# A change to a kernel

A Trainium2 kernel in raw Bass. Each change is traced through the code before it is run; then its result is given, and at the end why.

## The inputs

From the reference program:

~~~python
D_MODEL = 1024
BATCH = 1
SEQ = 512
DEPTH = 2
CHUNK = 64
Q_BLOCK = 128
N_MEM = 256
EPS = 1e-6
DA_HEADS = 4
DA_DIM = 64
DA_VDIM = 2 * DA_DIM
SB_HEADS = 4
SB_DIM = 64
MLA_HEADS = 4
MLA_NOPE = 64
MLA_ROPE = 32
MLA_V = 64
MLA_Q_RANK = 256
MLA_KV_RANK = 128
ROPE_THETA = 10000.0
NUM_BUCKETS = 32
MAX_DISTANCE = 128
MEM_HEADS = 4
MEM_DIM = 64
D_FF = 4 * D_MODEL
MIX_WIDTH = DA_HEADS * DA_VDIM + SB_HEADS * SB_DIM + MLA_HEADS * MLA_V
IN_SIZES = (DA_HEADS * 2 * DA_DIM, DA_HEADS * 2 * DA_DIM, DA_HEADS * DA_VDIM,
            SB_HEADS * SB_DIM, SB_HEADS * SB_DIM, SB_HEADS * SB_DIM,
            MLA_Q_RANK, MLA_KV_RANK, MLA_ROPE)
IN_COLS = sum(IN_SIZES)
HEAD_DIM = 64
N_MIXERS = 2
A_Q_HEADS = 16
A_KV_HEADS = 4
A_HALF_WINDOW = 128
B_GROUPS = ((128, 1), (512, 4), (2048, 16))
B_Q_HEADS = 8
B_KV_HEADS = 2
D_FF_2 = -(-8 * D_MODEL // (3 * 256)) * 256
A_QKV = (A_Q_HEADS + 2 * A_KV_HEADS) * HEAD_DIM
A_OUT = A_Q_HEADS * HEAD_DIM
N_B_LAYERS = DEPTH // 2
def setup_inputs(seed=0):
    out = dict(first_inputs(seed))
    for name, value in second_inputs(seed + 1).items():
        if name != "x":
            out[name + "_2"] = value
    return out
def setup_inputs(seed=0):
    import zlib
    import numpy as np
    out = dict(_drawn_inputs(seed))
    spreads = {}
    factors = {'mix_norm_g': 3.663,
     'da_q_norm_g': 8.0,
     'da_k_norm_g': 8.0,
     'da_subln_g': 8.0,
     'sb_out_g': 7.999,
     'mla_cq_norm_g': 8.0,
     'mla_ckv_norm_g': 6.316,
     'mla_q_norm_g': 8.0,
     'mla_k_norm_g': 8.0,
     'mla_out_g': 8.0,
     'memx_norm_g': 8.0,
     'mem_norm_g': 8.0,
     'mem_q_norm_g': 8.0,
     'mem_k_norm_g': 8.0,
     'ffn_norm_g': 3.57,
     'norm_mix_2': 6.577,
     'norm_ffn_2': 3.848,
     'a_sink_2': 8.0}
    for name, (base, spread) in spreads.items():
        noise = np.random.default_rng([zlib.crc32(name.encode()), seed]).standard_normal(out[name].shape)
        drawn = base * np.exp(spread * noise) if base else spread * noise
        out[name] = jnp.asarray(drawn.astype(out[name].dtype))
    for name, factor in factors.items():
        out[name] = (out[name] * factor).astype(out[name].dtype)
    return out
~~~

## The kernel

This version passes the check below. Parts that the changes do not touch are left out, as marked.

~~~python
import math
from contextlib import ExitStack
import numpy as np
import concourse.bass as bass
from concourse import mybir
F32 = mybir.dt.float32
F32R = mybir.dt.float32r
ACT = mybir.ActivationFunctionType
ALU = mybir.AluOpType
AX = mybir.AxisListType
P = 128
D = 1024
S = 512
KT = D // P
QT = S // P
# ... lines 16 to 21 left out
HD = 64
# ... lines 23 to 28 left out
FF_CHUNKS = D_FF // 256
# ... lines 30 to 40 left out
PN_LAYER = PN_FF + 2 * FF_CHUNKS
# ... lines 42 to 44 left out
G_IN, G_UQ, G_OUT, G_MQ, G_MO, G_FF = 3, 25, 32, 40, 42, 50
G_LAYER = G_FF + 2 * FF_CHUNKS
G_A = LAYERS * G_LAYER
G_B = G_A + 28 + 4 * FF2_CHUNKS
F_MIX = 25
F_LAYER = F_MIX + 8 * FF_CHUNKS
# ... lines 51 to 53 left out
ST_LAYER = 2
# ... lines 55 to 62 left out
BANKS = 4
SLOTS = 3
C_ID, C_ONE, C_NTRI, C_NONE, C_SBM, C_SBN, C_RECT = [P * i for i in range(7)]
C_EPS = C_RECT + P
# ... lines 67 to 173 left out
        self.left_act = sem("left_act")
        self.left_dve = sem("left_dve")
        self.g_tile = sem("g_tile")
        self.g_evac = sem("g_evac")
        self.f_tile = sem("f_tile")
# ... lines 179 to 207 left out
        self.bias = sem("wa_bias")
# ... lines 209 to 223 left out
        self.kv_ss = sem("mx_kv_ss")
        self.kv_rt = sem("mx_kv_rt")
        self.kv_r = sem("mx_kv_r")
# ... lines 227 to 285 left out
        self.dg = sem("me_dg")
# ... lines 287 to 293 left out
        self.hi = sem("raw_hi")
        self.lo = sem("raw_lo")
# ... lines 296 to 315 left out
        self.dg = sem(kind + "_dg")
# ... lines 317 to 324 left out
def build(nc, t, out):
    with ExitStack() as ctx:
# ... lines 327 to 332 left out
        HF = nc.alloc_sbuf_tensor_at("HF", [P, 2 * KT, S], F32, offset=h_at)
# ... lines 334 to 337 left out
        PROJ = sb("PROJ", [P, 18, S])
        PROJR = nc.alloc_sbuf_tensor_at("PROJR", [P, 18, S], F32R, offset=proj_at)
# ... lines 340 to 350 left out
        ATTR = nc.alloc_sbuf_tensor_at("ATTR", [P, 2560], F32R, offset=att_at)
        PTS = sb("PTS", [P, 2, S])
        SQ = sb("SQ", [P, 2, S])
        rs_at = nc.sbuf_base
        RS = sb("RS", [P, 2, S])
# ... lines 356 to 361 left out
        C = sb("C", [P, C_ALL])
# ... lines 363 to 366 left out
        SM = sb("SM", [P, 54])
# ... lines 368 to 373 left out
        PS = ctx.enter_context(nc.psum_tensor("PS", [P, 8, S], F32))
# ... lines 375 to 379 left out
        da = Attention(sem, "da", 0, split=False)
        mix = Mix(sem)
# ... lines 382 to 385 left out
        ident, ones = C[:, C_ID:C_ID + P], C[:, C_ONE:C_ONE + P]
# ... lines 387 to 389 left out
        eps = C[:, C_EPS:C_EPS + 1]
# ... lines 391 to 393 left out
        q_nope, q_rope, k_rope = PROJ[:, 4:6, :], PROJ[:, 6, :], PROJ[:, 7, :]
# ... lines 395 to 397 left out
        cq_lo = ATTR[:, 1536:2560].rearrange("p (t n) -> p t n", t=2)
        sq_kv = RS[:, 1, :]
        sq_cq = SQ
        sq_ya = PROJ[:, 4, :], PROJ[:, 5, :], PROJ[:, 6, :], HF[:, 7, :]
        sq_ml = [PTS[:, 0, :], PTS[:, 1, :]] + [HF[:, 13, :], HF[:, 14, :], HF[:, 15, :], HF[:, 5, :]]
        kv_root = SM[:, 0:QT]
# ... lines 404 to 423 left out
        TN_YA, TN_ML, TN_YB, TN_YC = range(4)
        TN_SQ = (0, 4, 9, 11, 12, 13)
        fed_bank = lambda n: 5 if n in (21, 22) else 6 + n % 2
# ... lines 427 to 530 left out
        def enter(eng, k):
            eng.wait_ge(s.left_pe, k)
            eng.wait_ge(s.left_act, k)
            eng.wait_ge(s.left_dve, k)
            apart(eng)
        @block.sync
        def _(sp):
# ... lines 538 to 610 left out
            def swiglu(l, first):
                def up(b, at, f0):
                    panel(b, at, KT, 256, t["ffn_w_in_2"][l, :, bass.ds(f0, 256)])
                b0 = first % 2
                for j in range(2):
                    up((b0 + j) % 2, first + j, j * D_FF2)
                with sp.Fori(0, (FF2_CHUNKS - 1) // 2) as c2:
                    for e in range(2):
                        at = c2 * 6 + (first + 2 + 3 * e)
                        for j in range(2):
                            up((b0 + e + j) % 2, at + j, c2 * 512 + ((e + 1) * 256 + j * D_FF2))
# ... lines 622 to 630 left out
            for x, pair in enumerate(DIL_PANELS):
                b, at = (PN_B + x) % 2, PN_B + x
                if pair is None:
# ... lines 634 to 654 left out
        def _(pool):
# ... lines 656 to 683 left out
                pool.tensor_scalar(y, y, gain, 1.0, ALU.mult, ALU.mult).then_inc(s.m_hi, 1)
                pool.wait_ge(s.m_hi, KT + 2 * i + 2)
                pool.tensor_tensor(mem_half(1, 1, i), y, mem_half(1, 0, i).bitcast(F32), ALU.subtract).then_inc(s.m_lo, 1)
            for L in range(LAYERS):
                pb = L * PN_LAYER
                for n in range(PN_IN + 8):
                    split(pb + n)
                for n in range(PN_IN + 8, PN_OUT):
# ... lines 692 to 698 stand in the diff
                for x, y in enumerate((q_rope, k_rope)):
                    pool.wait_ge(s.f_tile, L * F_LAYER + 5 + x + 1)
                    pool.tensor_tensor(y, y, cos, ALU.mult).then_inc(mix.cos, 1)
                for n in range(PN_OUT + 1, PN_LAYER):
                    split(pb + n)
                    i = (n - PN_FF) // 2 - 1
                    if L == 0 and (n - PN_FF) % 2 and 0 <= i < KT:
# ... lines 706 to 709 left out
            for h in range(A_Q):
                pool.tensor_scalar(win_bias(h), near, nsl_a[:, h, :], None, ALU.mult).then_inc(wa.bias, 1)
# ... lines 712 to 725 left out
        def _(pe):
# ... lines 727 to 729 left out
            def panel_t(b, at, tiles, g, bank0=0, n=S, tile_sem=None, evac=None, act=None, between=None):
                tile_sem, evac = tile_sem or s.g_tile, evac or s.g_evac
                act = act or (lambda k, lo: (Hl if lo else Hh)[:, k, 0:n])
                begin(at)
                first = True
                for j, (ks, m) in enumerate(tiles):
                    bank = PS[0:m, bank0 + j % BANKS, 0:n]
                    pe.wait_ge(evac, g + (j + 1))
                    for i, (col, k) in enumerate(ks):
                        end = i == len(ks) - 1
# ... lines 740 to 781 left out
            def fill_s(bank, toks, n, ks, w, act_k, tokens, begun):
                for q, i in enumerate(toks):
                    o = PS[:, bank, q * n:q * n + n]
                    for c, k in enumerate(ks):
                        hi, lo = tokens(Hh, act_k(k), i), tokens(Hl, act_k(k), i)
                        whi, wlo = w(WH, k), w(WL, k)
                        oo = o if len(whi.shape) == 2 else o.rearrange("p (h c) -> p h c", h=whi.shape[1])
                        ins = mm(oo, lo, whi, start=c == 0, stop=False)
                        if begun and q == 0 and c == 0:
# ... lines 791 to 853 left out
            def transpose_p(a, at, u, kts):
                pe.wait_ge(a.dg, at)
# ... lines 856 to 913 left out
            for L in range(LAYERS):
                pb, gb, st, nb, nn = L * PN_LAYER, L * G_LAYER, L * ST_LAYER, L * 8, L * 2
# ... lines 916 to 919 left out
                pe.wait_ge(s.g_evac, gb + 3)
                for i in range(MT):
                    for k in range(KT):
                        hi, lo = (mem_half(L, x, k)[:, P * i:P * i + P] for x in range(2))
# ... lines 924 to 940 left out
                pe.wait_ge(s.g_evac, BANKS + gb + G_IN)
                panel_t(1, pb + (PN_IN + 1), two_tiles(), g + 2, 2)
                pe.wait_ge(me.k_r, L + 1)
                for j in range(2):
                    for c in range(MT):
                        for hh in range(2):
                            a = 32 * c + 2 * j + hh
                            ins = mm(PS[HD * hh:HD * hh + HD, 7, 256 * j + P * c:256 * j + P * c + P],
                                     ident[0:HD, a:a + 1].to_broadcast([HD, HD]), memk_root, start=True, stop=True)
# ... lines 950 to 952 left out
                head_sums(da, L * 8, 0, 1)
# ... lines 954 to 960 left out
                head_sums(da, L * 8, 1, 1)
                values(0, 1)
                pe.wait_ge(s.hri, L + 1)
                head_spread(da, 0, range(4, 8))
                begin(pb + (PN_IN + 5))
                values(1, 0)
                pe.wait_ge(da.qk, L * 8 + 4)
                head_spread(da, 1, range(4, 8))
                values(1, 1)
                def dense_steps():
# ... lines 971 to 990 left out
                    for i in range(QT):
# ... lines 992 to 994 left out
                        for k in range(KT):
                            hi, lo, c = plain_tokens(Hh, k, i), plain_tokens(Hl, k, i), slice(k * 256, k * 256 + 256)
                            ins = mm(bank, lo, WH[0][:, c], start=k == 0, stop=False)
                            if i == 0 and k == 0:
                                ins.then_inc(s.panels_begun, 1)
                            mm(bank, hi, WL[0][:, c], start=False, stop=False)
                            ins = mm(bank, hi, WH[0][:, c], start=False, stop=k == KT - 1)
# ... lines 1002 to 1004 left out
                def scores(u):
                    h, i = divmod(u, QT)
                    n = causal(i)
                    if u == 0:
                        pe.wait_ge(da.qk, L * 8 + 8)
                    if u < 2:
                        pe.wait_ge(s.g_evac, BANKS + g + 11 + u)
                    if u >= 2:
                        pe.wait_ge(da.dg, L * 16 + u - 1)
                    for m in range(2):
                        r = slice(HD * m, HD * m + HD)
                        mm(PS[:, 2 * m + u % 2, 0:n], PROJ[r, h, P * i:P * i + P], PROJ[r, DA_HEADS + h, 0:n],
                           start=True, stop=True).then_inc(da.s, 1)
                def pt(u):
                    i = u % QT
                    pe.wait_ge(da.dg, L * 16 + u + 1)
                    if u:
                        pe.wait_ge(da.pc, L * 16 + u)
                    for c in range(i + 1):
                        p0 = S * (u % SLOTS) + c * P
                        ins = pe.transpose(PS[:, 4, c * P:c * P + P], ATT[:, p0:p0 + P], ident)
                    ins.then_inc(da.pt, 1)
                def pv(u):
                    h, i = divmod(u, QT)
                    pe.wait_ge(da.pc, L * 16 + (u + 1))
                    if i == 0 and h:
                        pe.wait_ge(da.y, L * DA_HEADS + h)
                    for c in range(i + 1):
                        ins = mm(PS[:, 5, P * i:P * i + P], dav[:, c, h * P:h * P + P], PTS[:, u % 2, c * P:c * P + P],
                                 start=c == 0, stop=c == i)
                    if i == QT - 1:
                        ins.then_inc(da.o, 1)
                b = (pb + PN_UQ) % 2
                fb, tn, gu = L * F_LAYER, L * 5, gb + G_UQ
                def token_sums(n, bank, parts, more=False):
                    for x, (sel, sq) in enumerate(parts):
                        pe.wait_ge(mix.sq, L * 13 + TN_SQ[n] + min(x + 1, TN_SQ[n + 1] - TN_SQ[n]))
# ... lines 1042 to 1060 stand in the diff
                    if u == 0:
                        pe.wait_ge(da.qk, L * 8 + 7)
                        next(dense)
                    if u < n_units:
                        scores(u)
                    for x in steps[1 if u == 0 else 0:len(steps) // 2]:
                        next(dense)
                    if u >= 2:
                        pt(u - 2)
                    if u == n_units:
                        begin(pb + PN_UQ)
                    if u >= n_units:
                        up_query(u - n_units)
                    for x in steps[len(steps) // 2:]:
# ... lines 1075 to 1083 stand in the diff
                    pe.wait_ge(s.f_evac, fb + n + (4 if n == 22 else 3))
                    return PS[:, fed_bank(n), :]
                def token_spread(bank, n, row, wide=HD):
                    for c in range(QT):
                        for x in range(P // wide):
                            a = 32 * c + row + x
# ... lines 1090 to 1112 stand in the diff
                token_spread(feed(4), TN_YA, 6, P)
                def sb_scores(tp):
                    it = L * 2 + tp
                    order = (0, 2), (1, 0), (0, 0), (1, 1), (0, 1), (1, 2), (0, 3), (1, 3)
                    for x, (hh, j) in enumerate(order):
                        r = slice(HD * hh, HD * hh + HD)
                        if x == 5:
# ... lines 1120 to 1157 left out
                def out_steps():
                    for i in range(KT):
# ... lines 1160 to 1163 left out
                        bank = feed(OUT_FEED[i])
                        for k in range(4):
# ... lines 1166 to 1172 left out
                            if k == 3:
                                ins.then_inc(s.f_tile, 1)
# ... lines 1175 to 1179 left out
                pe.wait_ge(s.g_evac, gu + 7 + BANKS)
                pe.wait_ge(mix.rt, tn + TN_YA + 1)
# ... lines 1182 to 1184 left out
                token_sums(TN_ML, 5, [(sums_lhs(0, False), sq_ml[0]), (sums_lhs(1, False), sq_ml[1]), (quart(0), sq_ml[2]),
                                      (quart(1), sq_ml[3]), (sums_lhs(2, False), sq_ml[4]), (sums_lhs(3, False), sq_ml[5]),
                                      (C[:, C_CQ:C_CQ + 32], sq_cq[:, 0, :]), (C[:, C_CQ:C_CQ + 32], sq_cq[:, 1, :])]).then_inc(mix.ss, 1)
                for x, y in enumerate((q_rope, k_rope)):
                    mm(feed(5 + x), ROT[:, :], y, start=True, stop=True).then_inc(s.f_tile, 1)
# ... lines 1190 to 1196 left out
                pe.wait_ge(mix.r, tn + TN_ML + 1)
                for x in range(4):
                    token_spread(feed(11 + x), TN_ML, 2 * x)
                for x in range(2):
                    token_spread(feed(15 + x), TN_ML, 4 * x, MLA_ROPE)
# ... lines 1202 to 1257 left out
                for u in range(2 * QT):
                    if u + 2 < 2 * QT:
                        scores(u + 2)
                    if u in (2, 3):
                        pe.wait_ge(mix.r, tn + TN_YB + 1)
# ... lines 1263 to 1270 left out
                begun = []
# ... lines 1272 to 1289 left out
                pe.wait_ge(mix.r, tn + TN_YC + 1)
# ... lines 1291 to 1293 left out
                pe.wait_ge(mix.rt, tn + TN_YC + 1)
                for k in (4, 5):
                    output(4, k)
                pe.wait_ge(mix.r, tn + TN_YC + 2)
# ... lines 1298 to 1399 left out
                def up(c):
                    hidden_t(1, pb + 2 * c + PN_FF - 1, 2 * (c % 2), s.ulo, L * 32 + c * 2 - 2,
                             (lambda: norm_spread(nn + 1)) if c == 1 else None)
# ... lines 1403 to 1457 left out
            def swiglu(first, g0, f0, u0, norm, between=None):
                b0 = first % 2
                def up(c, e, b, at):
                    hidden_t(b, at, 0, s.r32, c * 2 + (u0 - 66))
                    hidden_t((b + 1) % 2, at + 1, 2, s.ulo, c * 2 + u0)
# ... lines 1463 to 1606 left out
            def dense_steps():
                b = (PN_B + 4) % 2
                begin(PN_B + 4)
                for x in range(4):
# ... lines 1611 to 1613 left out
                    for k in range(KT):
                        hi, lo, c = plain_tokens(Hh, k, x), plain_tokens(Hl, k, x), slice(k * 256, k * 256 + 256)
# ... lines 1616 to 1792 left out
            for i in range(QT - 1):
                pe.transpose(PS[:, 4 + i, 3 * P:S], PROJ[:, KT - 1, P * i:P * i + P], ident).then_inc(s.f_tile, 1)
# ... lines 1795 to 1797 left out
            ins.then_inc(s.f_tile, 1)
        @block.scalar
        def _(act):
# ... lines 1801 to 1808 left out
            def norm_root(b, sums=7):
                act.wait_ge(s.nsum, b + KT)
                f(RS[:, 0, 0:P], PS[:, sums, 0:P], ACT.Sqrt, scale=1.0 / D, bias=eps).then_inc(s.nrs, 1)
# ... lines 1812 to 1818 left out
            def norm_roots(b, tiles, src, width):
# ... lines 1820 to 1822 left out
                f(RS[:, 0, 0:P], PS[:, 7, 0:P], ACT.Sqrt, scale=1.0 / width, bias=eps).then_inc(s.nrs, 1)
            def norm_high(b, tiles, dst=0, shift=None, order=lambda x: x):
                for i in range(tiles):
# ... lines 1826 to 1828 left out
                    else:
                        f(Hh[:, dst + i, :], order(h32[:, i % 3, :]), ACT.Identity, bias=shift(i)).then_inc(s.nhi, 1)
# ... lines 1831 to 1844 left out
            def head_roots(a, stage, tiles, width=HD):
                act.wait_ge(a.ss, (stage + 1) * tiles // 4)
                at = 3 * (stage + a.turn)
                f(PS[:, 7, :], PS[:, 7, :], ACT.Sqrt, scale=1.0 / width, bias=eps).then_inc(s.hr, 1)
# ... lines 1849 to 1854 left out
            def exp_unit(a, at, u, n):
                act.wait_ge(a.nm, at)
                b, p0 = u % SLOTS, S * (u % SLOTS)
                f(ATT[:, p0:p0 + n], PS[:, b, 0:n], ACT.Exp, bias=nmx(b), accum_out=lsum(b)).then_inc(a.e, 1)
# ... lines 1859 to 1888 left out
            f(SM[:, SM_MR:SM_MR + MT], SM[:, SM_MS:SM_MS + MT], ACT.Sqrt, scale=1.0 / D, bias=eps).then_inc(s.su_act, 1)
            act.wait_ge(s.su_pc, 1)
            f(SM[:, SM_C:SM_C + KT], PA[:, 104:112], ACT.Silu)
            for i in range(KT):
                act.wait_ge(s.su_tr, i + 1)
                f(mem_half(0, 0, i), PS[:, i % BANKS, 0:N_MEM], ACT.Copy, scale=pa1[:, G_MEM, 0, i, :]).then_inc(s.m_hi, 1)
            root_next()
            for i in range(1, KT, 2):
# ... lines 1897 to 1901 left out
                if i == 1:
                    act.dma_start(scratch.rearrange("m (c r) j -> (m c) r j", c=16),
                                  ATT[:, 0:REL].rearrange("p (r j) -> p r j", r=1).to_broadcast([P, 8, REL])).then_inc(s.skew_out, 16)
# ... lines 1905 to 1908 left out
            f(NSINK[:, :, :], SINK[:, :, :], ACT.Copy, scale=-1.0).then_inc(s.nsink, 1)
# ... lines 1910 to 1915 left out
            act.drain().then_inc(s.left_act, 1)
            for L in range(LAYERS):
                gb, st, nb, nn = L * G_LAYER, L * ST_LAYER, L * 8, L * 2
                enter(act, st + 1)
# ... lines 1920 to 1922 left out
                for j in range(2):
                    copy_fill(MEMK[:, j, :], j, gb + j, n=N_MEM)
                    act.wait_ge(s.g_evac, BANKS + gb + j + 1)
# ... lines 1926 to 1932 left out
                f(memk_root, PS[0:HD, 3, 0:P], ACT.Sqrt, scale=1.0 / HD, bias=eps[0:HD, :]).then_inc(me.k_rt, 1)
                copy_fill(MEMV[:, :, :], 2, gb + 2)
                g = gb + G_IN
                for x in range(8):
                    copy_fill(PROJ[:, x, :], x % BANKS, g + x)
                    act.wait_ge(s.g_evac, BANKS + g + x + 1)
                    head_square(da, L * 8, x, PROJ[:, x, :])
                head_roots(da, L, 8)
# ... lines 1941 to 1945 left out
                def take_dense(x):
                    bank = 6 + x % 2
                    if x < 2:
                        act.wait_ge(s.g_tile, g + 12 + x + 1)
                        f(sq_cq[:, x, :], PS[:, bank, :], ACT.Square)
                        f(PROJR[:, 12 + x, :], PS[:, bank, :], ACT.Copy, scale=PC[:, K_CQ0 + x, L, :]).then_inc(mix.cq_hi, 1)
                    elif x == 2:
                        act.wait_ge(s.g_evac, BANKS + g + 14)
                        act.wait_ge(s.g_tile, g + 15)
                        f(sq_kv, PS[:, bank, :], ACT.Square)
                        f(PROJ[:, 14, :], PS[:, bank, :], ACT.Copy).then_inc(s.g_evac, 1)
                    elif x in (4, 5):
                        act.wait_ge(s.g_tile, g + 12 + x + 1)
                        f(PROJ[:, 4 + x, :], PS[:, bank, :], ACT.Copy, scale=HD ** -0.5).then_inc(s.g_evac, 1)
# ... lines 1960 to 1964 left out
                for u in range(n_units + 2):
                    if u == n_units + 1:
                        root_next()
                    if u < n_units:
                        n = causal(u % QT)
                        y, z = ATT[:, S * (u % SLOTS):S * (u % SLOTS) + n], PS[:, 2 + u % 2, 0:n]
                        for m in range(2):
                            act.wait_ge(da.m, L * 32 + (2 * u + m + 1))
                            f(z if m else y, z if m else y, ACT.Exp, scale=-1.0, bias=nmx(u % 2, 2)[:, m:m + 1],
                              accum_out=lsum(u % 2, 2)[:, m:m + 1]).then_inc(da.e, 1)
                    if u >= 2:
                        n = causal((u - 2) % QT)
                        act.wait_ge(da.pt, L * 16 + (u - 1))
                        f(PTS[:, u % 2, 0:n], PS[:, 4, 0:n], ACT.Copy).then_inc(da.pc, 1)
                    for x in da_dense(u) if u < n_units else ():
                        take_dense(x)
                    if u >= 5 and u % QT == 1:
                        h = u // QT - 1
# ... lines 1983 to 1991 stand in the diff
                def high(k):
                    act.wait_ge(mix.yn, L * KT + k + 1)
                    f(Hh[:, k, :], PS[:, fed_bank(Y_FEED[k]), :], ACT.Copy).then_inc(mix.yh, 1)
                def taken(n, dst, square_to=None, scale=1.0):
                    bank = PS[:, n % BANKS, :]
                    act.wait_ge(s.g_tile, gu + n + 1)
                    if square_to is not None:
# ... lines 1999 to 2014 stand in the diff
                high(2)
                high(3)
                psf = PS[:, :, :].rearrange("p a n -> p (a n)")
                def stick(tp):
                    it = L * 2 + tp
                    act.wait_ge(mix.z, it + 1)
                    if tp:
# ... lines 2022 to 2026 left out
                    for hh in range(2):
                        act.wait_ge(mix.x, it * 6 + hh + 1)
                        f(sb_head(ATT, hh), sb_head(ATT, hh), ACT.Exp, scale=-1.0).then_inc(mix.x, 1)
                    for hh in range(2):
                        act.wait_ge(mix.x, it * 6 + 2 + hh + 1)
                        f(sb_head(ATT, hh), sb_head(ATT, hh), ACT.Ln, bias=1.0).then_inc(mix.x, 1)
# ... lines 2033 to 2047 left out
                token_root(TN_YB, 5, 1.0 / HD, eps)
                for u in range(-1, 2 * QT):
                    if u + 1 < 2 * QT:
# ... lines 2051 to 2053 left out
                        for hh in range(2):
                            act.wait_ge(mix.m, L * 16 + 2 * (u + 1) + hh + 1)
                            f(ml_p(u + 1, hh)[:, 0:n], ml_s(u + 1, hh)[:, 0:n], ACT.Exp, bias=ml_nmx(u + 1, hh),
# ... lines 2057 to 2061 left out
                    if u in (2, 3):
                        high(2 + u)
# ... lines 2064 to 2072 left out
                high(6)
                token_root(TN_YC + 1, 5, 1.0 / HD, C[:, C_YCB:C_YCB + 1])
                high(7)
                def raw_high(n, g, dst, gain):
                    for i in range(KT):
                        act.wait_ge(s.g_evac, BANKS + g + i + 1)
                        f(dst[:, i, :], X[:, i, :], ACT.Copy, scale=pa1[:, gain, L, i, :]).then_inc(raw.hi, 1)
# ... lines 2080 to 2082 left out
                raw_high(L * 16, gb + G_OUT, PROJR, G_MEMX)
                act.wait_ge(s.g_tile, gb + G_MQ + 1)
                f(mem_q[:, 0, :], PS[:, 0, :], ACT.Copy, scale=PC[:, K_MEMQ, L, :]).then_inc(me.q0, 1)
# ... lines 2086 to 2089 left out
                f(mem_root, PS[:, 2, 0:P], ACT.Sqrt, scale=1.0 / HD, bias=C[:, C_MLB:C_MLB + 1]).then_inc(me.rt, 1)
                f(SM[:, SM_MR:SM_MR + 1], eps, ACT.Exp)
# ... lines 2092 to 2094 left out
                for u in range(2 * QT + 1):
                    if u < 2 * QT:
                        tp, i = divmod(u, QT)
                        for hh in range(2):
                            act.wait_ge(me.nm, L * 8 + u + 1)
                            f(mem_p(u, hh), PS[:, 4 + 2 * (u % 2) + hh, 0:N_MEM], ACT.Exp, scale=mem_rs[:, i, 2 * tp + hh:2 * tp + hh + 1],
                              bias=mem_nm(u)[:, hh:hh + 1], accum_out=mem_l(u)[:, hh:hh + 1]).then_inc(me.e, 1)
# ... lines 2102 to 2110 left out
                f(RS[:, 0, 0:P], PS[:, 7, 0:P], ACT.Sqrt, scale=1.0 / D, bias=eps).then_inc(s.nrs, 1)
                act.wait_ge(s.nbc, nn + 2)
                f(RS[:, 1, :], PS[:, 7, :], ACT.Copy).then_inc(raw.rs, 1)
                for c in range(FF_CHUNKS):
                    for j in range(2):
                        act.wait_ge(s.g_evac, gb + c * 2 + (G_FF + j + 5))
# ... lines 2117 to 2120 left out
                act.drain().then_inc(s.left_act, 1)
# ... lines 2122 to 2136 left out
            for j in range(2):
                d = PROJ[:, 8 + 2 * j, :], PROJ[:, 9 + 2 * j, :]
                lo, hi = slice(0, HD), slice(HD, P)
# ... lines 2140 to 2143 left out
                f(d[1][hi, :], PS[hi, j, :], ACT.Copy).then_inc(s.g_evac, 1)
            for j in range(2):
                copy_fill(av[:, 2 * j:2 * j + 2, :], 2 + j, G_A + 2 + j)
            def query(T, bank):
                act.wait_ge(s.g_tile, G_A + 4 + T + 1)
                f(PROJ[:, T, :], PS[:, bank, :], ACT.Copy, scale=HD ** -0.5).then_inc(s.g_evac, 1)
            for T in range(2):
                query(T, T)
            for p in range(WIN_PAIRS + 4):
# ... lines 2153 to 2156 left out
                if p < WIN_PAIRS:
                    act.wait_ge(wa.sink, p + 1)
                    k0, k1 = window(p % QT)
                    for hh in range(2):
                        act.wait_ge(wa.m, 2 * p + hh + 1)
                        y = win_p(p, hh)[:, 0:1 + P * (k1 - k0)]
                        f(y, y, ACT.Exp, scale=-1.0, bias=dil_nmx(p, hh), accum_out=dil_lsum(p, hh)).then_inc(wa.e, 1)
# ... lines 2164 to 2174 left out
            act.drain().then_inc(s.left_act, 1)
# ... lines 2176 to 2180 left out
            act.drain().then_inc(s.left_act, 1)
            enter(act, ST_B)
            norm_high(32, KT, shift=lambda i: MOD[:, 48 + i:49 + i], order=by_residue)
            for j in range(B_GROUPS):
                d = PROJ[:, 12 + 2 * j, :], PROJ[:, 13 + 2 * j, :]
                lo, hi = slice(0, HD), slice(HD, P)
# ... lines 2187 to 2190 left out
                f(d[1][hi, :], PS[hi, j, :], ACT.Copy).then_inc(s.g_evac, 1)
            copy_fill(bv0, 3, G_B + 3)
            def query(T, bank):
                act.wait_ge(s.g_tile, G_B + T + 1)
                o = DIL_TILES[T] % (B_Q // 2)
                f(PROJ[:, DIL_TILES[T], :], PS[:, bank, :], ACT.Copy, scale=C[:, C_SLB + o:C_SLB + o + 1]).then_inc(s.g_evac, 1)
            for T in range(4, 8):
                query(T, T % BANKS)
            for p in range(DIL_PAIRS + 4):
# ... lines 2200 to 2207 left out
                if p < DIL_PAIRS:
                    for hh in range(2):
                        act.wait_ge(di.m, 2 * p + hh + 1)
                        y = dil_p(p, hh)
                        f(y, y, ACT.Exp, scale=-1.0, bias=dil_nmx(p, hh), accum_out=dil_lsum(p, hh)).then_inc(di.e, 1)
# ... lines 2213 to 2222 left out
            act.drain().then_inc(s.left_act, 1)
# ... lines 2224 to 2227 left out
            for i in range(KT):
# ... lines 2229 to 2232 left out
                f(PROJ[:, i, :], X[:, i, :], ACT.Copy, scale=pafin[:, i:i + 1]).then_inc(s.nh, 1)
            act.wait_ge(s.nsum, 48 + KT + 1)
            f(end_rs, PS[:, 7, 0:QT], ACT.Sqrt, scale=1.0 / D, bias=eps).then_inc(s.nrs, 1)
            act.wait_ge(s.nbc, 9)
            act.wait_ge(s.nrinv, 9)
            for i in range(QT):
                f(projf[:, 4096 + D * i:4096 + D * i + S], PS[:, i, :], ACT.Copy, scale=end_rs[:, i:i + 1]).then_inc(s.nhi, 1)
        @block.vector
        def _(dve):
            v = dve
            def norm_inverse(n):
                v.wait_ge(s.nrs, n + 1)
                v.reciprocal(RS[:, 0, 0:P], RS[:, 0, 0:P]).then_inc(s.nrinv, 1)
            def norm(b, n, tiles, src, gain, dst=0, shift=None, order=lambda x: x):
                v.wait_ge(s.nbc, n + 1)
                for i in range(tiles + 1):
# ... lines 2249 to 2252 left out
                    if i >= 1:
                        o = i - 1
                        v.wait_ge(s.nhi, b + i)
                        hi = Hh[:, dst + o, :].bitcast(F32)
                        if shift is None:
                            v.tensor_tensor(Hl[:, dst + o, :], h32[:, o % 3, :], hi, ALU.subtract).then_inc(s.nlo, 1)
                        else:
                            v.scalar_tensor_tensor(Hl[:, dst + o, :], order(h32[:, o % 3, :]), shift(o), hi, ALU.add, ALU.subtract).then_inc(s.nlo, 1)
# ... lines 2261 to 2266 left out
            def softmax_units(a, base, n, width):
                for u in range(n + 1):
# ... lines 2269 to 2272 left out
                    if u >= 1:
                        v.wait_ge(a.e, at)
                        v.reciprocal(rsum(o), lsum(o)).then_inc(a.r, 1)
# ... lines 2276 to 2278 left out
                    if u >= 1:
                        y = slot(u - 1, width(u - 1))
                        v.wait_ge(a.r, at)
                        v.tensor_scalar(y, y, rsum(o), None, ALU.mult).then_inc(a.dg, 1)
            def split_out(a, at, dst, src, hi):
                v.wait_ge(a.y, at)
                v.tensor_tensor(dst, src, hi, ALU.subtract).then_inc(a.yl, 1)
# ... lines 2286 to 2288 left out
            def roots_inverse(a, stage):
                at = 3 * (stage + a.turn)
                v.wait_ge(s.hr, at + 1)
                v.reciprocal(PS[:, 7, :], PS[:, 7, :]).then_inc(s.hr, 1)
# ... lines 2293 to 2303 left out
            v.tensor_copy(RS[0:32, 0, 0:P].rearrange("p (m c) -> p m c", m=8),
                          projf[0:32, 6144 + REL:6144 + REL + 8].rearrange("p (m o) -> p m o", o=1).to_broadcast([32, 8, 16])).then_inc(s.su_rb, 1)
            for x, y in enumerate((ident, sbneg, rect)):
                v.tensor_copy(EXACT[:, x, :], y)
            v.wait_ge(s.su_act, 2 + MT + 1)
            v.reciprocal(SM[:, SM_MS:SM_MS + MT], SM[:, SM_MR:SM_MR + MT]).then_inc(s.su_ri, 1)
# ... lines 2310 to 2345 left out
            v.drain().then_inc(s.left_dve, 1)
            for L in range(LAYERS):
                gb, st, nb, nn = L * G_LAYER, L * ST_LAYER, L * 8, L * 2
                enter(v, st + 1)
# ... lines 2350 to 2352 left out
                v.reciprocal(memk_root, memk_root).then_inc(me.k_r, 1)
# ... lines 2354 to 2366 left out
                pair_norms(da, L, 8, lambda x: PROJ[:, x, :], lambda x: PC[:, K_DAK if x >= 4 else K_DAQ, L, :], lambda x: 4 + x % 4)
                n_units = DA_HEADS * QT
                for u in range(n_units + 1):
                    if u < n_units:
                        h, n = u // QT, causal(u % QT)
                        y, z = ATT[:, S * (u % SLOTS):S * (u % SLOTS) + n], PS[:, 2 + u % 2, 0:n]
                        for m in range(2):
                            v.wait_ge(da.s, L * 32 + 2 * u + m + 1)
                            v.tensor_tensor_reduce(z if m else y, z if m else PS[:, u % 2, 0:n], DB[:, h * 2 + m, S - n:S], -1.0, 3e38,
                                                   ALU.add, ALU.min, nmx(u % 2, 2)[:, m:m + 1]).then_inc(da.m, 1)
                    if u >= 1:
# ... lines 2378 to 2380 left out
                        v.wait_ge(da.e, L * 32 + 2 * u)
                        v.reciprocal(rsum(o, 2), lsum(o, 2)).then_inc(da.r, 1)
                        v.wait_ge(da.r, at + 1)
                        v.tensor_scalar(r1, r1, NLAM[:, L, :], None, ALU.mult).then_inc(da.r, 1)
                        v.tensor_scalar(y, y, r0, None, ALU.mult).then_inc(da.r, 1)
                        v.wait_ge(da.r, at + 3)
                        v.scalar_tensor_tensor(y, z, r1, y, ALU.mult, ALU.add).then_inc(da.dg, 1)
                    for x in da_dense(u) if u < n_units else ():
                        if x < 2:
# ... lines 2390 to 2402 stand in the diff
                    v.scalar_tensor_tensor(fed(Y_FEED[k]), PROJ[:, Y_TILE[k], :], PC[:, kind, L, :], fed(Y_FEED[k]),
                                           ALU.mult, ALU.mult).then_inc(mix.yn, 1)
                def low(k):
                    v.wait_ge(mix.yh, L * KT + k + 1)
# ... lines 2407 to 2422 stand in the diff
                    v.wait_ge(s.g_tile, gu + 5 + j + 1)
                    v.tensor_copy(mlv[:, 2 * j:2 * j + 2, :], PS[:, (5 + j) % BANKS, :].rearrange("p (i c) -> p i c", i=2)).then_inc(s.g_evac, 1)
                low(2)
                normed(3)
                low(3)
                for x in range(2):
                    n = 5 + x
                    v.wait_ge(s.f_tile, fb + n + 1)
                    v.tensor_tensor(PROJ[:, x, :], fed(n), sin, ALU.mult).then_inc(s.f_evac, 1)
                token_inverse(TN_ML)
                for x, y in enumerate((q_rope, k_rope)):
                    v.wait_ge(s.f_evac, BANKS + fb + 5 + x + 1)
# ... lines 2435 to 2455 left out
                for x in range(4):
                    n = 11 + x
                    y = k_nope[:, x - 2, :] if x >= 2 else q_nope[:, x, :]
                    v.wait_ge(s.f_tile, fb + n + 1)
                    v.scalar_tensor_tensor(y, y, PC[:, K_MLAK if x >= 2 else K_MLAQ, L, :], fed(n), ALU.mult, ALU.mult).then_inc(s.f_evac, 1)
                for x, y in enumerate((q_rope, k_rope)):
                    n = 15 + x
                    v.wait_ge(s.f_tile, fb + n + 1)
# ... lines 2464 to 2479 left out
                token_inverse(TN_YB)
                out(7)
                for u in range(2 * QT):
# ... lines 2483 to 2489 left out
                    if u in (2, 3):
                        low(2 + u)
# ... lines 2492 to 2494 left out
                token_inverse(TN_YC)
                normed(6)
                low(6)
                token_inverse(TN_YC + 1)
                normed(7)
                low(7)
                def raw_low(i, n, dst, hi, gain):
                    v.wait_ge(raw.hi, n + i + 1)
                    v.scalar_tensor_tensor(dst, X[:, i, :], pa1[:, gain, L, i, :], hi.bitcast(F32), ALU.mult, ALU.subtract).then_inc(raw.lo, 1)
                for i in range(KT + 1):
                    if i < KT:
                        residual(i, i, s.g_tile, s.g_evac, gb + G_OUT + i)
                    if i >= 1:
                        raw_low(i - 1, L * 16, PROJR[:, KT + i - 1, :], PROJR[:, i - 1, :], G_MEMX)
                v.wait_ge(s.g_tile, gb + G_MQ + 2)
                v.tensor_scalar(mem_q[:, 1, :], PS[:, 1, :], PC[:, K_MEMQ, L, :], None, ALU.mult).then_inc(me.q1, 1)
                v.wait_ge(me.tr, L + 1)
                v.reciprocal(mem_rs, PS[:, 3, 0:P].rearrange("p (i x) -> p i x", i=QT)[:, :, 0:MEM_HEADS]).then_inc(me.r, 1)
# ... lines 2513 to 2525 left out
                for u in range(2 * QT):
                    v.wait_ge(me.e, L * 16 + 2 * u + 2)
                    v.reciprocal(mem_rl(u), mem_l(u)).then_inc(me.l, 1)
                    v.wait_ge(me.l, L * 8 + u + 1)
                    for hh in range(2):
                        y = mem_p(u, hh)
                        v.tensor_scalar(y, y, mem_rl(u)[:, hh:hh + 1], None, ALU.mult).then_inc(me.dg, 1)
# ... lines 2533 to 2542 left out
                v.reciprocal(RS[:, 0, 0:P], RS[:, 0, 0:P]).then_inc(s.nrinv, 1)
                v.wait_ge(raw.rs, L + 1)
                def lo(c, e):
                    for j in range(2):
                        v.wait_ge(s.g_tile, gb + c * 2 + (G_FF + j + 1))
# ... lines 2548 to 2590 left out
                v.drain().then_inc(s.left_dve, 1)
# ... lines 2592 to 2730 left out
~~~

## The check

Each version is built for the chip and then run in the instruction-level simulator with its race detector on. The run must end, and the outputs must be finite and agree with the reference within bounds. A version can fail by a data race, a semaphore race, a deadlock, NaN or inf, wrong values, a read of memory that it has not written, or a refusal by the build. The simulator fills memory that was never written with NaN and refuses most reads of bytes that still belong to an earlier tile.

## Change 1, to the kernel above

~~~diff
--- before.py
+++ after.py
@@ -692,7 +692,7 @@
                     for q in range(4):
                         split_part(pb + n, q, 16 * L + 4 * (n - PN_IN - 8) + q)
                 split(pb + PN_OUT)
-                pool.wait_ge(mix.kv_ss, L + 1)
+                enter(pool, L * ST_LAYER + 2)
                 pool.memset(eps_l, 0.0)
                 pool.tensor_tensor(sq_ml[3], PROJ[:, 15, :], PROJ[:, 15, :], ALU.mult).then_inc(mix.rope, 1)
                 pool.tensor_scalar(k_rope, PROJ[:, 15, :], PC[:, K_ROPEK, L, :], 1.0, ALU.mult, ALU.mult).then_inc(mix.rope, 1)
@@ -1042,19 +1042,21 @@
                         for c in range(QT):
                             ins = mm(PS[32 * c:32 * c + 32, bank, 0:P], sel, sq[:, P * c:P * c + P], start=x == 0, stop=x == len(parts) - 1 and not more)
                     return ins
-                def up(n, ks, hi, lo, col):
-                    bank = PS[:, n % BANKS, :]
-                    pe.wait_ge(s.g_evac, gu + n + 1)
-                    for k in range(ks):
+                def up(n, ks, hi, lo, col, begun=0, ended=None):
+                    bank, ended = PS[:, n % BANKS, :], ks if ended is None else ended
+                    if begun == 0:
+                        pe.wait_ge(s.g_evac, gu + n + 1)
+                    for k in range(begun, ended):
                         c = slice(col + 384 * k, col + 384 * k + P)
                         ins = mm(bank, WL[b][:, c], hi(k), start=k == 0, stop=False)
                         if n == 0 and k == 0:
                             ins.then_inc(s.panels_begun, 1)
                         mm(bank, WH[b][:, c], lo(k), start=False, stop=False)
                         ins = mm(bank, WH[b][:, c], hi(k), start=False, stop=k == ks - 1)
-                    ins.then_inc(s.g_tile, 1)
-                def up_query(x):
-                    up(x, 2, lambda k: PROJR[:, 12 + k, :], lambda k: cq_lo[:, k, :], P * x)
+                    if ended == ks:
+                        ins.then_inc(s.g_tile, 1)
+                def up_query(x, begun=0, ended=2):
+                    up(x, 2, lambda k: PROJR[:, 12 + k, :], lambda k: cq_lo[:, k, :], P * x, begun, ended)
                 dense, n_units = dense_steps(), DA_HEADS * QT
                 for u in range(n_units + 2):
                     steps = da_steps(u) if u < n_units else ()
@@ -1075,9 +1077,18 @@
                         next(dense)
                     if u >= 2:
                         pv(u - 2)
-                up_query(2)
+                pe.wait_ge(da.dg, L * 16 + 16)
+                for c in range(QT):
+                    ins = mm(PS[:, 3, c:c + 1], sq_kv[:, P * c:P * c + P], ones[:, 0:1], start=True, stop=True)
+                ins.then_inc(mix.kv_ss, 1)
                 token_sums(TN_YA, 4, [(sums_lhs(x, True), sq_ya[x]) for x in range(4)]).then_inc(mix.ss, 1)
+                pe.wait_ge(s.g_evac, gu + BANKS)
+                pe.wait_ge(mix.kv_r, L + 1)
+                for c in range(QT):
+                    ins = mm(PS[:, fed_bank(0), P * c:P * c + P], kv_root[:, c:c + 1].to_broadcast([P, P]), ident, start=True, stop=True)
+                ins.then_inc(s.f_tile, 1)
                 pe.drain().then_inc(s.left_pe, 1)
+                up_query(2, 0, 1)
                 enter(pe, st + 2)
                 emptied = lambda n: fb + BANKS + n + 1
                 def feed(n):
@@ -1090,23 +1101,16 @@
                             ins = mm(bank[wide * x:wide * x + wide, P * c:P * c + P], ident[:, a:a + 1].to_broadcast([P, wide]), roots(n),
                                      start=True, stop=True)
                     ins.then_inc(s.f_tile, 1)
-                for c in range(QT):
-                    ins = mm(PS[:, 5, c:c + 1], sq_kv[:, P * c:P * c + P], ones[:, 0:1], start=True, stop=True)
-                ins.then_inc(mix.kv_ss, 1)
-                pe.wait_ge(mix.kv_r, L + 1)
-                bank = feed(0)
-                for c in range(QT):
-                    ins = mm(bank[:, P * c:P * c + P], kv_root[:, c:c + 1].to_broadcast([P, P]), ident, start=True, stop=True)
-                ins.then_inc(s.f_tile, 1)
                 pe.wait_ge(mix.r, tn + TN_YA + 1)
-                for x in range(2):
-                    token_spread(feed(1 + x), TN_YA, 2 * x, P)
+                token_spread(feed(1), TN_YA, 0, P)
+                up_query(2, 1, 2)
+                token_spread(feed(2), TN_YA, 2, P)
                 pe.wait_ge(s.f_evac, emptied(0))
                 for tp in range(2):
                     up(3 + tp, 1, lambda k: Hh[:, 4, :], lambda k: Hl[:, 4, :], 768 + P * tp)
                 token_spread(feed(3), TN_YA, 4, P)
                 for j in range(2):
-                    pe.wait_ge(s.g_evac, gu + BANKS)
+                    pe.wait_ge(s.g_evac, gu + BANKS + 2 + j)
                     fill_s((5 + j) % BANKS, (2 * j, 2 * j + 1), 256, [0],
                            lambda W, k: W[b][:, 1024:1280],
                            lambda k: 4, plain_tokens, False)
@@ -1983,9 +1987,7 @@
                         act.wait_ge(da.o, L * DA_HEADS + (h + 1))
                         square(sq_ya[h], PS[:, 5, :])
                         f(PROJ[:, h, :], PS[:, 5, :], ACT.Copy).then_inc(da.y, 1)
-                act.drain().then_inc(s.left_act, 1)
-                enter(act, st + 2)
-                fb, tn, gu = L * F_LAYER, L * 5, gb + G_UQ
+                tn, gu = L * 5, gb + G_UQ
                 def token_root(n, bank, scale, bias):
                     act.wait_ge(mix.ss, tn + n + 1)
                     f(roots(n), PS[:, bank, 0:P], ACT.Sqrt, scale=scale, bias=bias).then_inc(mix.rt, 1)
@@ -1999,16 +2001,18 @@
                         square(square_to, bank)
                     return f(dst, bank if len(dst.shape) == 2 else bank.rearrange("p (i c) -> p i c", i=dst.shape[1]), ACT.Copy, scale=scale)
                 act.wait_ge(mix.kv_ss, L + 1)
-                f(kv_root, PS[:, 5, 0:QT], ACT.Sqrt, scale=1.0 / P, bias=eps).then_inc(mix.kv_rt, 1)
+                f(kv_root, PS[:, 3, 0:QT], ACT.Sqrt, scale=1.0 / P, bias=eps).then_inc(mix.kv_rt, 1)
                 token_root(TN_YA, 4, 1.0 / HD, eps)
                 taken(0, q_nope[:, 0, :], sq_ml[0]).then_inc(s.g_evac, 1)
-                taken(1, q_nope[:, 1, :], sq_ml[1]).then_inc(s.g_evac, 1)
+                act.drain().then_inc(s.left_act, 1)
+                enter(act, st + 2)
                 act.wait_ge(mix.kv_n, L + 1)
                 f(Hh[:, 4, :], PS[:, 6, :], ACT.Copy).then_inc(mix.kv_hi, 1)
+                taken(1, q_nope[:, 1, :], sq_ml[1]).then_inc(s.g_evac, 1)
                 act.wait_ge(s.g_tile, gu + 3)
                 square(sq_ml[2], PS[:, 2, :])
+                high(0)
                 f(q_rope, PS[:, 2, :], ACT.Copy, scale=PC[:, K_ROPEQ, L, :]).then_inc(s.g_evac, 1)
-                high(0)
                 high(1)
                 for tp in range(2):
                     taken(3 + tp, k_nope[:, tp, :], sq_ml[4 + tp]).then_inc(s.g_evac, 1)
@@ -2390,13 +2394,16 @@
                             v.wait_ge(mix.cq_hi, L * 2 + x + 1)
                             v.scalar_tensor_tensor(cq_lo[:, x, :], PS[:, 6 + x % 2, :], PC[:, K_CQ0 + x, L, :], PROJR[:, 12 + x, :].bitcast(F32),
                                                    ALU.mult, ALU.subtract).then_inc(s.g_evac, 1)
-                v.drain().then_inc(s.left_dve, 1)
-                enter(v, st + 2)
                 fb, tn, gu = L * F_LAYER, L * 5, gb + G_UQ
                 fed = lambda n: PS[:, fed_bank(n), :]
                 def token_inverse(n):
                     v.wait_ge(mix.rt, tn + n + 1)
                     v.reciprocal(roots(n), roots(n)).then_inc(mix.r, 1)
+                v.wait_ge(mix.kv_rt, L + 1)
+                v.reciprocal(kv_root, kv_root).then_inc(mix.kv_r, 1)
+                token_inverse(TN_YA)
+                v.drain().then_inc(s.left_dve, 1)
+                enter(v, st + 2)
                 def normed(k):
                     kind = K_SUBLN if k < 4 else K_SBO if k < 6 else K_MLAO
                     v.wait_ge(s.f_tile, fb + Y_FEED[k] + 1)
@@ -2407,16 +2414,13 @@
                     v.tensor_tensor(Hl[:, k, :], fed(Y_FEED[k]), Hh[:, k, :].bitcast(F32), ALU.subtract).then_inc(s.f_evac, 1)
                 def out(i):
                     residual(i, 6 + OUT_FEED[i] % 2, s.f_tile, s.f_evac, fb + OUT_FEED[i])
-                v.wait_ge(mix.kv_rt, L + 1)
-                v.reciprocal(kv_root, kv_root).then_inc(mix.kv_r, 1)
-                token_inverse(TN_YA)
                 v.wait_ge(s.f_tile, fb + 1)
                 v.scalar_tensor_tensor(fed(0), PROJ[:, 14, :], PC[:, K_CKV, L, :], fed(0), ALU.mult, ALU.mult).then_inc(mix.kv_n, 1)
                 v.wait_ge(mix.kv_hi, L + 1)
                 v.tensor_tensor(Hl[:, 4, :], fed(0), Hh[:, 4, :].bitcast(F32), ALU.subtract).then_inc(s.f_evac, 1)
                 normed(0)
+                low(0)
                 normed(1)
-                low(0)
                 low(1)
                 normed(2)
                 for j in range(2):
~~~

### Trace

1. The hunks in order.
   - Pool: the wait on `mix.kv_ss` becomes `enter(pool, L*ST_LAYER+2)`.
   - PE `up`/`up_query`: gain `begun`/`ended`, so one accumulation group can be issued in two parts.
   - PE stage end: the ckv sums go to bank 3, columns 0:4. The ckv spread goes to bank 6, now under `s.g_evac` and `mix.kv_r`. `left_pe` follows, then the first half of `up_query(2)` in bank 2.
   - PE after `enter`: the old ckv block goes, the second half of `up_query(2)` sits between feeds 1 and 2, and the fills wait for `gu + BANKS + 2 + j`.
   - ACT: the stage drain moves behind `kv_root`, `token_root(TN_YA)` and `taken(0)`. `taken(1)` moves behind the Hh 4 write, `high(0)` moves ahead of the `q_rope` copy, and the name `fb` goes.
   - DVE: both reciprocals precede its drain, and `low(0)` precedes `normed(1)`.

2. Pool. The old `kv_ss` increment came after PE's `enter`, so it implied all three stage exits. `enter` waits for `left_pe`, `left_act` and `left_dve` directly. Pool then writes `sq_ml[3]` = HF 14 and `k_rope` = PROJ 7. Their former readers, the dense matmuls and the head-3 scores, lie before PE's drain. PE's exit needs no panel past PN_UQ, so Pool standing there blocks nothing. The body of `apart` is left out. The protection is not weaker.

3. Bank 3. Is a score still being read when the sums land? Unit 15 has u%2 = 1, so its z is `PS[:, 3, :]`. DVE's last read of it is the `scalar_tensor_tensor` that raises `da.dg` to L*16+16. PE executes `pe.wait_ge(da.dg, L * 16 + 16)` first. Four one-column matmuls with `start=True` follow. The Trainium skill says `first_mm` clears bits over the bank, not data, so columns 0 to 2 survive. The next writer of bank 3 is `up(3)`, after `enter`, and ACT reads bank 3 before its drain.

4. The sums' input. `sq_kv` = RS[:,1,:] is written by ACT in `take_dense(2)` with no increment of its own. The next ACT instruction increments `g_evac`, and PE later waits for `da.pc` from far later ACT work in `pv(15)`. The Trainium skill gives ScalarE a strict FIFO queue, so the square is finished by then.

5. `kv_root` = SM[:,0:4] and `roots(TN_YA)` are now written before the stage barrier. Could they lie over `nmx`, `lsum` or `rsum`, whose places are left out? ACT writes them after `mix.kv_ss`, which follows `dg` 16. Each DVE use of those columns for units 0 to 15 precedes that increment, and so do ACT's own uses, whose `da.e` DVE waits for before it raises `da.dg`. Even an overlap would be ordered.

6. Bank 6 under f tile 0. The old `feed(0)` waited for `f_evac` fb+3, which in layer 1 is an eviction from the previous layer. The new line waits for `g_evac` gu+4. The counter carries four credits, so gu tiles must be emptied, and the dense tiles used banks 6 and 7. Could `taken(0)` stand in for a missing dense evacuation? DVE's `cq_lo` evacuations come in iterations before the `dg` of unit 15. The visible dense evacuations on ACT precede `taken(0)` in its queue, and `taken(0)` follows `mix.ss`, which follows `dg` 16. The first gu increments are the intended ones, and bank 6 is free.

7. Writes by `taken(0)` before the exit. It writes PROJ 4 and PTS 0. PROJ 4 is `sq_ya[0]`, read by `token_sums`; PTS 0 is read by `pv(14)`. `token_root` first waits for `mix.ss`, raised by the last matmul of `token_sums`. The Trainium skill says matmuls complete in program order, so both reads are over.

8. Exit cycle. PE raises `kv_ss`, then `ss`, then waits for `kv_r`. ACT supplies `kv_rt` and `rt`. DVE supplies `kv_r` and `r` without entering the stage. ACT's `g_tile` gu+1 was raised inside the unit loop. All three drains are reachable.

9. Split of `up_query(2)`. The first call waits for gu+3 and runs k=0 with `start`, leaving the group open with no `g_tile`. The second runs k=1 with `stop` and raises `g_tile` to gu+3. Between them PE writes only bank 7, so no other `first_mm` touches bank 2. Both halves run after `left_pe`: may the new stage overwrite their inputs PROJR 12/13, `cq_lo` (ATT 1536 to 2559), WL[b] or WH[b]? ACT's `k_nope` waits for g_tile gu+4 and up. The printed Pool lines from its `enter` to its next `split` do not write those bytes. ATT is rewritten on the stick path, after PE scores issued later. Panel b is not released before PN_OUT is begun. The inputs stay.

10. The new feed chain. PE: feed 1 in bank 7 (needs f count fb), `up_query(2,1,2)`, then feed 2 in bank 6, needing tile 0 emptied. DVE: `kv_n`, the Hl 4 write with its `f_evac`, `normed(0)`, `low(0)`. ACT: Hh 4, `taken(1)`, g_tile gu+3, the square, `high(0)`, `q_rope`, `high(1)`. `low(0)` needs `high(0)`, which needs `normed(0)` and gu+3; PE gives both before it can block on feed 2. `normed(1)` then needs feed 2, which needs only tile 0. Feed 3 needs tile 1 emptied by `low(0)`. No loop forms.

11. The fill waits. Tile 5 is in bank 1 and waits for gu+6, thus two evacuations: only ACT's tiles 0 and 1 can supply them. Tile 6 is in bank 2 and waits for gu+7. Could DVE's evacuation of tile 5 count in place of ACT's tile 2, now later than `high(0)`? DVE reaches that copy only after `low(1)`, which waits for `high(1)`, and `high(1)` follows the `q_rope` copy that increments for tile 2. So the third increment is always tile 2's. `up(4)` in bank 0 waits for gu+5, tile 0.

12. Remaining checks. The `mix.sq` order stays 0, 1, 2, 4, 5 for TN_ML. Bank 7 passes DVE, ACT, DVE under `yn`, `yh`, then `f_evac` to feed 3. ACT's dropped `fb` appears in no printed ACT line after it; some ACT lines are left out.

13. The riskiest new access is the fill into bank 2 under gu+7, closed by `low(1)` standing ahead of DVE's tile-5 copy. The next is bank 3, closed by the `da.dg` wait. No fault follows from the printed lines; the forecast is that the change passes.

Verdict before the run: it passes the check (chance of passing: 84 in 100).

### Result

The version passed the check.

## Why change 1 passed

A near version failed with a data race:

~~~text
PsumBankConflict: PSUM bank conflict (core 0): PE WRITE(PS) and the earlier Activation READ(PS) both use PSUM bank 2, partitions 0-31, and nothing orders them: the earlier instruction is Activation instruction #173 and engine PE is only synchronized with Activation instructions through #172.
Prior Instruction I-15053 : ACT Activation out=[dt.float32@PROJ_set+3072:[[9216, 128], [1, 512]]] in=[dt.float32@PS_set+1024:[[4096, 128], [1, 512]], 0, dt.float32@PC_set+24:[[28, 128], [1, 1]], 0] func=ActivationFunctionType.Copy  update:S[g_evac]++1
[cut]
~~~

From that version to this one:

~~~diff
--- before.py
+++ after.py
@@ -1111,5 +1111,5 @@
                 token_spread(feed(3), TN_YA, 4, P)
                 for j in range(2):
-                    pe.wait_ge(s.g_evac, gu + BANKS)
+                    pe.wait_ge(s.g_evac, gu + BANKS + 2 + j)
                     fill_s((5 + j) % BANKS, (2 * j, 2 * j + 1), 256, [0],
                            lambda W, k: W[b][:, 1024:1280],
~~~

The riskiest place is bank 2: the second fill writes `(5 + j) % BANKS` = 2, which ACT still reads in `f(q_rope, PS[:, 2, :], ...)`. The line that orders them is `pe.wait_ge(s.g_evac, gu + BANKS + 2 + j)`: gu+7 for j=1, less the four credits, needs three evacuations past gu. They are ACT's tiles 0, 1 and 2. DVE's tile-5 copy cannot stand in, because it follows `low(1)`, which waits for `high(1)`, which ACT issues after the `q_rope` copy.

The near version waited only for `gu + BANKS`, which the four credits and the gu earlier evacuations meet with none of tiles 0 to 2. Its message names a PE write and an ACT Copy from bank 2 to `PROJ_set+3072`, tile 6, the `q_rope` copy that updates `g_evac`. PE was ordered only through ACT #172, one instruction short; #172 is likely `high(0)`, and the PE write, whose own line is cut, is the second fill: it is PE's first write to bank 2 after tile 2, and the wait that differs stands directly before it. In the kernel before the change, `q_rope` stood ahead of `high(0)`, so `high(0)`, `low(0)` and the `f_evac` wait of `feed(3)` covered it. The change swapped the two. The rule, from the message: accesses of two engines to one PSUM bank and partitions must be ordered; the PSUM skill page says the same.

On a chip. No chip run of this version is shown, and a pass in the simulator leaves that open.

The trace in hindsight. The forecast was right. Step 11 decided it: it shows that the third evacuation must be tile 2's, and step 13 names that fill as the riskiest access. One step is loosely put: step 10 says of feed 1 "needs f count fb"; by `fb + n + (4 if n == 22 else 3)` the value waited for is fb+4, which is fb evacuations besides the four credits and none of this layer, so the conclusion holds. Step 9's remark on ATT and the release of panel b, and the body of `apart` in step 2, rest on left-out lines; the pass settles them for the simulator.

To carry over. When a PSUM read is moved behind the instruction whose increment used to cover it, recount every later write to that bank: the wait, less its credits, must need that read's own increment or one that can only follow it.
